# A change to a kernel

A Trainium2 kernel in raw Bass. Each change is traced through the code before it is run; then its result is given, and at the end why.

## The inputs

From the reference program:

~~~python
D_MODEL = 1024
BATCH = 1
SEQ = 256
DEPTH = 2
N_MIXERS = 2
N_RG_LAYERS = (DEPTH + 1) // 2
N_NSA_LAYERS = DEPTH // 2
RMS_EPS = 1e-6
D_FF = 4 * D_MODEL
D_RNN = D_MODEL
RG_BLOCKS = 4
RG_BLOCK_W = D_RNN // RG_BLOCKS
CONV_W = 4
RG_C = 8.0
N_HEADS = 16
HEAD_DIM = D_MODEL // N_HEADS
N_KV_GROUPS = 4
HEADS_PER_GROUP = N_HEADS // N_KV_GROUPS
CMP_LEN = 32
CMP_STRIDE = 16
CMP_RATIO = CMP_LEN // CMP_STRIDE
SLC_LEN = 64
N_SELECT = 16
WINDOW = 512
Q_BLOCK = 128
Q_COLS = N_HEADS * HEAD_DIM
KV_COLS = N_KV_GROUPS * HEAD_DIM
GATE_COLS = 3 * N_HEADS
NSA_IN_COLS = Q_COLS + 6 * KV_COLS + GATE_COLS
ALIBI_MAX = 8.0
NEG_INF = -1e30
FORCE_BONUS = 1e4
CHUNK = 64
N_A = DEPTH // 2
N_B = DEPTH - N_A
ALPHA = (2.0 * DEPTH) ** 0.25
BETA = (8.0 * DEPTH) ** -0.25
A_HEAD_DIM = 64
A_HEADS = D_MODEL // A_HEAD_DIM
LORA_W = 64
LORA_A = 64
LORA_G = 128
GN_EPS = 64e-5
B_HEAD_DIM = 64
B_HEADS = D_MODEL // (2 * B_HEAD_DIM)
SUBLN_EPS = 1e-5
REL_BUCKETS = 32
REL_MAX_DIST = 128
def setup_inputs(seed=0):
    out = dict(first_inputs(seed))
    for name, value in second_inputs(seed + 1).items():
        if name != "x":
            out[name + "_2"] = value
    return out
def setup_inputs(seed=0):
    import zlib
    import numpy as np
    out = dict(_drawn_inputs(seed))
    spreads = {}
    factors = {'norm_mix': 4.052,
     'norm_final': 2.861,
     'rg_b_a': 8.0,
     'rg_b_x': 8.0,
     'nsa_b_gate': 51.377,
     'nsa_pe_k': 60.474,
     'nsa_pe_v': 39.862,
     'a_w1_2': 5.345,
     'a_w2_2': 5.247,
     'a_a0_2': 6.697,
     'a_lnx_g_2': 16.612,
     'a_lnx_b_2': 44.118,
     'b_lam_2': 3.976,
     'b_subln_g_2': 5.523,
     'norm_ffn': 3.864}
    for name, (base, spread) in spreads.items():
        noise = np.random.default_rng([zlib.crc32(name.encode()), seed]).standard_normal(out[name].shape)
        drawn = base * np.exp(spread * noise) if base else spread * noise
        out[name] = __import__('jax').numpy.asarray(drawn.astype(out[name].dtype))
    for name, factor in factors.items():
        out[name] = (out[name] * factor).astype(out[name].dtype)
    return out
~~~

## The kernel

This version passes the check below. Parts that the changes do not touch are left out, as marked.

~~~python
import math
from contextlib import ExitStack
import concourse.bass as bass
import numpy as np
from concourse import mybir
P = 128
D = 1024
T = 256
NC = D // P
FF = 4 * D
TILE = 4096
RING = 3
# ... lines 13 to 23 left out
CH = 64
NT = T // CH
# ... lines 26 to 57 left out
CONST_COLS = [("dist", T), ("cmp_bias", 2 * 2 * 8 * NCMP), ("cmp_valid", 2), ("ident", P), ("mean_d", P),
              ("mean_head", P), ("head", 30), ("seg", T), ("gram_mask", 2 * CH), ("inv_mask", LEVELS * CH),
# ... lines 60 to 67 left out
TURN, BANK, USE = {}, [], []
def _turns(name, n, first=None):
    TURN[name] = len(BANK)
# ... lines 71 to 114 left out
for _n, _w in [("w_k", 4), ("w_h", 1), ("a_h", 1), ("g_h", 1), ("w_z", 4), ("a_z", 4), ("kk", 1), ("g_z", 4), ("kk_b", 4),
               ("w_r", 4), ("w_v", 4), ("bonus", 4), ("vt", 4), ("gram_b", 8), ("gram_l", 4), ("bt", 4),
               ("gram_k", 8), ("kt", 4)]:
# ... lines 118 to 121 left out
for _t in range(NT):
    _turns(("wkv", _t), 4 if _t < NT - 1 else 3)
# ... lines 124 to 137 left out
        _turns(("subln", (_u - 5) // 2), 1)
_mixer_turns(3)
_mlp_turns(3)
TURN_OF = {"rg_x0": ("rg_x0", 1), "rg_x1": ("rg_x1", 1), "rg_gates": ("rg_gates", 7), "rg_y0": ("rg_y", 1),
           "rg_y1": ("rg_y", 3), "rg_o0": (("acc", 1, (1, 0)), 0), "rg_o1": (("acc", 1, (1, 1)), 0),
           "nsa_c": ("c_in", 1), "nsa_q0": ("q", 1), "nsa_q1": ("q", 3), "nsa_w1": ("c_hid", 0), "nsa_k": ("k", 1),
           "nsa_v": ("v", 1), "nsa_o0": (("acc", 3, (1, 0)), 0), "nsa_o1": (("acc", 3, (1, 1)), 0),
           "rw_k0": ("w_k", 1), "rw_k1": ("w_k", 3), "rw_lora": ("g_z", 3), "rw_r0": ("w_r", 1), "rw_r1": ("w_r", 3),
           "rw_v0": ("w_v", 1), "rw_v1": ("w_v", 3), "rw_o0": (("acc", 5, (1, 0)), 0), "rw_o1": (("acc", 5, (1, 1)), 0),
           "da_q0": ("da_q", 1), "da_q1": ("da_q", 3), "da_k0": ("da_k", 1), "da_k1": ("da_k", 3),
           "da_v0": ("da_v", 1), "da_v1": ("da_v", 3), "da_o0": (("acc", 7, (1, 0)), 0), "da_o1": (("acc", 7, (1, 1)), 0)}
def build(nc, weights, params, consts, rows, heads, t5, x_in, out):
    f32 = mybir.dt.float32
    f32r = mybir.dt.float32r
    bf16 = mybir.dt.bfloat16
    ALU = mybir.AluOpType
    ACT = mybir.ActivationFunctionType
    AX = mybir.AxisListType
    ctx = ExitStack()
    with ctx:
        def sb(name, shape, dt=f32):
            return ctx.enter_context(nc.sbuf_tensor(name, shape, dt))
        ring_at = (nc.sbuf_base + 31) // 32 * 32
        ring = sb("ring", [P, RING, TILE])
        work_at = (nc.sbuf_base + 31) // 32 * 32
        work = sb("work", [P, 17, NC * T])
        x = sb("x", [P, 2, D])
        par = sb("par", [P, NPARAM])
        con_at = (nc.sbuf_base + 31) // 32 * 32
        con = sb("con", [P, NCONST])
        small = sb("small", [P, 640])
        nst = sb("nst", [P, 20 * 2 * NORMS])
        zeros = sb("zeros", [P, P], bf16)
        def over(name, i, shape):
            return nc.alloc_sbuf_tensor_at(name, shape, f32r, offset=work_at + 4 * NC * T * i)
        psum = ctx.enter_context(nc.psum_tensor("psum", [P, 8, 512], f32))
        tv_dram = nc.dram_tensor("t5_bias", [8, 384], f32, kind="Internal").ap()
        low = nc.alloc_sbuf_tensor_at("w_low", [P, RING, TILE], f32r, offset=ring_at)
        high = over("w_high", 0, [P, 2, TILE])
        act_split = over("act_split", 4, [P, NC, 2, T])
        act_raw = work[:, 4:6, :].rearrange("p a f -> p (a f)").rearrange("p (c s t) -> p c s t", c=NC, s=2)
        JUNK, XN = 14, 15
        spread_at = (con_at + 4 * (T + 2 * 2 * 8 * NCMP + 2 - D)) // 32 * 32
        spread = nc.alloc_sbuf_tensor_at("spread", [16, D], f32, offset=spread_at)
        scales = work[:, 16, :].rearrange("p (r d) -> p r d", r=2)
        up_split = over("up_split", 6, [P, 4, 2, T])
        up_relu = work[:, 7, 0:1024].rearrange("p (m t) -> p m t", m=4)
        up_sq = work[:, 7, 1024:2048].rearrange("p (m t) -> p m t", m=4)
        up_relu_tokens = work[:, 7, 0:1024].rearrange("p (h f) -> p h f", h=2)
        up_sq_tokens = work[:, 7, 1024:2048].rearrange("p (h f) -> p h f", h=2)
        RG_H, RG_XC, RG_R, RG_I, RG_A, RG_U, RG_Y = 6, 8, 11, 12, 13, 14, 15
        rg_xp = work[:, 6:8, :].rearrange("p a f -> p (a f)")[:, 0:NC * (T + 3)].rearrange("p (c t) -> p c t", c=NC)
        xc_split = over("xc_split", 9, [P, NC, 2, T])
        xc_raw = work[:, 9:11, :].rearrange("p a f -> p (a f)").rearrange("p (c s t) -> p c s t", c=NC, s=2)
        NSA_Q = 6
        nsa_k = work[:, 7, 0:1024].rearrange("p (b c t) -> p b c t", b=2, c=2)
        nsa_v = work[:, 7, 1024:2048].rearrange("p (k b g d) -> p k b g d", k=2, b=2, g=4)
        nsa_bias = work[:, 8:10, :].rearrange("p a f -> p (a f)").rearrange("p (u k) -> p u k", u=16)
        c_in = work[:, 13, 0:1024].rearrange("p (v c t) -> p v c t", v=2, c=2)
        c_s = work[:, 13, 1024:1024 + 480].rearrange("p (a n) -> p a n", n=NCMP)
        c_blocks = work[:, 12, 0:2 * CMP_LEN * 2 * NCMP].rearrange("p (v l n) -> p v l n", v=2, l=CMP_LEN)
        c_p = work[:, 10, 0:1024].rearrange("p (h q j n) -> p h q j n", h=2, q=2, j=8)
        c_pT = work[:, 10, 1024:2048].rearrange("p (h c t) -> p h c t", h=2, c=2)
        nsa_s = work[:, 11:14, :].rearrange("p a f -> p (a f)").rearrange("p (u q b k) -> p u q b k", u=6, q=2, b=2)
        nsa_pT = work[:, 14:16, :].rearrange("p a f -> p (a f)")[:, 0:3072].rearrange("p (u b t) -> p u b t", u=4, b=2)
        gate_split = over("gate_split", 14, [P, 2, NC * 48])
        gate_rows = work[0:48, 15, 0:T]
        c_v = small[:, 0:256].rearrange("p (h c d) -> p h c d", h=2, c=2)
        c_hid = small[:, 256:256 + 4 * NCMP].rearrange("p (v n) -> p v n", v=2)
        c_k = small[:, 320:320 + 2 * NCMP]
        gates = small[:, 352:448].rearrange("p (q b h) -> p q b h", q=2, b=3)
        SM_MAX, SM_SUM, SM_FAC, SM_CMAX, SM_CSUM = 448, 472, 496, 520, 576
        SM_NLAM, SM_GSUB, SM_LAM, SM_BGATE, SM_SP = 560, 562, 564, 566, 568
# ... lines 211 to 217 stand in the diff
        def units(i):
            return work[:, i, :].rearrange("p (c n t) -> p c n t", c=NC, n=NT)
        rw_y = units(RW_Y)
        rw_ar = work[:, 4:6, :].rearrange("p a f -> p (a f)").rearrange("p (c n a t) -> p c n a t", c=NC, n=NT, a=2)
        rw_gk = work[:, 2:4, :].rearrange("p a f -> p (a f)").rearrange("p (c n t) -> p c n t", c=NC, n=NT)
        rw_gb = work[:, 8:10, :].rearrange("p a f -> p (a f)").rearrange("p (c n t) -> p c n t", c=NC, n=NT)
        rw_s = work[:, RW_X, 0:512].rearrange("p (c i) -> p c i", c=NC)
        rw_g = work[:, RW_X, 512:1024].rearrange("p (c i) -> p c i", c=NC)
        rw_u = work[:, RW_X, 1024:1536].rearrange("p (c i) -> p c i", c=NC)
        head_rstd = small[0:16, 0:T]
        lora_h = small[:, 0:512].rearrange("p (a t) -> p a t", a=2)
        rw_pc = small[:, 512:544].rearrange("p (c n) -> p c n", c=NC)
        DA_Q, DA_K, DA_V, DA_O, DA_SQ = 6, 7, 8, 14, 15
        da_v = work[:, DA_V, :].rearrange("p (k f) -> p k f", k=2)
        da_bias = work[:, 9:11, :].rearrange("p a f -> p (a f)")[:, 0:3072].rearrange("p (h k) -> p h k", h=8)
        da_flipped = work[:, 11:13, :].rearrange("p a f -> p (a f)")[:, 0:3072].rearrange("p (h k) -> p h k", h=8)
        da_s = work[:, 11:13, :].rearrange("p a f -> p (a f)")[:, 0:3072].rearrange("p (u s k) -> p u s k", u=4, s=2)
        da_pT = work[:, 13, 0:768].rearrange("p (u t) -> p u t", u=2)
        da_rstd = work[:, 13, 768:768 + 1024].rearrange("p (i t) -> p i t", i=2)
        tv_rows = work[:, 12, 0:384]
        t5_onehot = work[0:32, 13, 0:384]
        sems = {}
        def sig(name):
            if name not in sems:
                sems[name] = ctx.enter_context(nc.semaphore(name))
            return sems[name]
        slot_full = [sig(f"slot_full{i}") for i in range(RING)]
        bank_filled = sig("bank_filled")
        bank_taken = [sig(f"bank_taken{i}") for i in range(8)]
        params_in = sig("params_in")
        x_loaded = [sig(f"x_loaded{th}") for th in range(2)]
        weights_high, weights_split = sig("weights_high"), sig("weights_split")
        def col(name, i=0, n=1):
            at, w = PARAM_AT[name]
            return par[:, at + i:at + i + n]
        def cst(name, parts=slice(0, P)):
            at, w = CONST_AT[name]
            return con[parts, at:at + w]
        def buf(i, n=1):
            return work[:, i:i + n, :].rearrange("p a f -> p (a f)")
        def chunks(i):
            return work[:, i, :].rearrange("p (c t) -> p c t", c=NC)
        def view(ap, pattern):
            return bass.AP(ap.tensor, ap.offset, [list(ap.ap[0])] + [list(d) for d in pattern])
        def bank(q, n=512):
            return psum[:, BANK[q], 0:n]
        def bank2(q, a=2):
            return psum[:, BANK[q], :].rearrange("p (a t) -> p a t", a=a)
        def half(i):
            return slice(64 * i, 64 * i + 64)
        def xt(th, n):
            return x[:, th, 512 * n:512 * n + 512]
        def read_out(eng, q):
            eng.wait_ge(bank_taken[BANK[q]], USE[q] + 1)
        def tile_done(eng, name):
            if name[0:2] == "up":
                layer, b = name[2:].split("_")
                eng.wait_ge(bank_filled, TURN[("up", int(layer), int(b))] + (4 if int(b) else 3))
            elif name[0:4] == "down":
                layer, b = (int(i) for i in name[4:].split("_"))
                if b < FBLOCKS - 1:
                    eng.wait_ge(sig("down_done"), (FBLOCKS - 1) * layer + b + 1)
                else:
                    eng.wait_ge(bank_filled, ACC[2 * layer + 2][(1, 1)] + 1)
            elif name == "rw_lora":
                eng.wait_ge(bank_filled, TURN["g_z"] + 4)
            else:
                turn, i = TURN_OF[name]
                eng.wait_ge(bank_filled, TURN[turn] + i + 1)
        class Count:
            def __init__(self, eng):
                self.eng, self.n, self.last = eng, {}, None
            def done(self, ins, name):
                self.n[name] = self.n.get(name, 0) + 1
                self.last = name
                ins.then_inc(sig(name), 1)
            def taken(self, ins, q):
                self.last = f"bank_taken{BANK[q]}"
                self.n[self.last] = USE[q] + 1
                ins.then_inc(bank_taken[BANK[q]], 1)
# ... lines 298 to 322 left out
        def _(pe):
# ... lines 324 to 358 left out
            def project(name, q, src, ready=None, warm=0, beside=None):
                w_hi, w_lo = split_tile(name)
                for m in range(4):
# ... lines 362 to 365 left out
                    for k in range(NC):
# ... lines 367 to 371 left out
                        last = product(bank2(q + m // 2)[:, m % 2, :], w_hi[:, at:at + P], w_lo[:, at:at + P],
# ... lines 373 to 377 left out
            def project_whole(name, q, src, ready=None, warm=0):
                w = whole_tile(name)
                for m in range(4):
# ... lines 381 to 384 left out
                    for k in range(NC):
                        if m == 0 and ready:
                            ready(k)
                        last = mm(bank2(q + m // 2)[:, m % 2, :], w[:, k * 512 + m * P:k * 512 + m * P + P],
# ... lines 389 to 516 left out
            for blk in range(4):
                pe.wait_ge(sig("xc_split"), blk + 1)
                for g in range(2):
                    q = TURN["rg_gates"] + 2 * blk + g
                    open_bank(q)
                    for m in range(2):
                        for k in range(2):
                            at = ((g * 4 + blk) * 2 + k) * 256 + m * P
                            last = product(bank2(q)[:, m, :], w_hi[:, at:at + P], w_lo[:, at:at + P],
# ... lines 526 to 696 left out
            def lora_down(q0, w, at, rows, hid, hid_turn):
                read_out(pe, hid_turn)
                for m in range(NC):
# ... lines 700 to 702 left out
                    last = mm(bank2(q)[:, m % 2, :], w[rows, at + m * P:at + m * P + P], hid,
# ... lines 704 to 722 left out
            def head_spread(q0):
                for c in range(NC):
# ... lines 725 to 727 left out
                    last = mm(bank2(q)[:, c % 2, :], spread[:, c * P:c * P + P], head_rstd, start=True, stop=True)
                    if c % 2:
                        last.then_inc(bank_filled, 1)
            def per_unit(q, c0, fn, width):
                open_bank(q)
                for c in range(c0, c0 + 512 // (NT * width)):
                    for tc in range(NT):
                        for hf in range(2):
                            at = ((c - c0) * NT + tc) * width
# ... lines 737 to 783 left out
            for i in range(4):
                per_unit(TURN["bt"] + i, 2 * i, swap(chunks(RW_B)), CH)
            for c in range(NC):
                per_unit(TURN["gram_k"] + c, c, lambda hf, c, tc: (
                    chunks(RW_K)[hf, c, tc * CH:tc * CH + CH],
                    rw_ar[hf, c, tc, :, :].rearrange("p a t -> p (a t)")), 2 * CH)
            for i in range(4):
                per_unit(TURN["kt"] + i, 2 * i, swap(chunks(RW_K)), CH)
            for l in range(1, LEVELS):
                pe.wait_ge(sig("inv_masked"), l)
                for i in range(4):
# ... lines 795 to 797 left out
                    else:
                        pe.wait_ge(sig("inv_first"), 2)
                    per_unit(TURN[("inv_t", l)] + i, 2 * i, lambda hf, c, tc: (
                        units(RW_LM)[hf, c, tc, :], units(RW_X)[hf, c, tc, :]), CH)
                for i in range(4):
                    read_out(pe, TURN[("inv_t", l)] + i)
                    if l < LEVELS - 1:
                        per_unit(TURN[("inv_xy", l)] + 2 * i, 2 * i, lambda hf, c, tc: (
                            rw_y[hf, c, tc, :], units(RW_T1)[hf, c, tc, :]), CH)
                        per_unit(TURN[("inv_xy", l)] + 2 * i + 1, 2 * i, lambda hf, c, tc: (
                            units(RW_T1)[hf, c, tc, :], rw_y[hf, c, tc, :]), CH)
                    else:
                        per_unit(TURN[("inv_xy", l)] + i, 2 * i, lambda hf, c, tc: (
                            units(RW_T1)[hf, c, tc, :], rw_y[hf, c, tc, :]), CH)
            for i in range(4):
                read_out(pe, TURN[("inv_xy", LEVELS - 1)] + i)
                read_out(pe, TURN["vt"] + i)
                read_out(pe, TURN["bt"] + i)
                read_out(pe, TURN["kt"] + i)
            for c in range(NC):
                read_out(pe, TURN["gram_k"] + c)
            for tc in range(NT):
# ... lines 820 to 831 left out
                heads(q, [lambda hf, c: (rw_gk[hf, c, tc, 0:CH], units(RW_VT)[hf, c, tc, :])]
# ... lines 833 to 836 left out
                heads(q + 2, [lambda hf, c: (rw_u[hf, c, :], rw_gb[hf, c, tc, CH:2 * CH]),
                              lambda hf, c: (units(RW_VT)[hf, c, tc, :], rw_gk[hf, c, tc, CH:2 * CH])]
                      + [lambda hf, c: (rw_s[hf, c, :], rw_ar[hf, c, tc, 1, :])] * (tc > 0))
                if tc < NT - 1:
                    heads(q + 3, [lambda hf, c: (units(RW_BT)[hf, c, tc, :], rw_u[hf, c, :]),
                                  lambda hf, c: (units(RW_KT)[hf, c, tc, :], units(RW_VT)[hf, c, tc, :])])
            read_out(pe, TURN[("wkv", NT - 1)] + 2)
# ... lines 844 to 913 left out
        def _(act):
# ... lines 915 to 917 left out
            def filled(q):
                act.wait_ge(bank_filled, q + 1)
# ... lines 920 to 941 left out
            def acts_high(i, th, n):
                q = TR[i][(th, n)]
                filled(q)
                done(A(act_split[:, 4 * n:4 * n + 4, 0, P * th:P * th + P], bank2(q, 4), ACT.Copy), "acts_high")
            def norm(i, next_tile=None):
                def out(th):
                    for n in range(2):
                        if i == 4:
                            q = TR[4][(th, n)]
                            filled(q)
                            taken(A(chunks(RW_X8)[:, 4 * n:4 * n + 4, P * th:P * th + P], bank2(q, 4), ACT.Copy), q)
# ... lines 953 to 981 left out
            def mlp(layer, next_tile):
# ... lines 983 to 986 left out
                def first_high(th):
                    q = TURN[("up", layer, 0)] + 1 + 2 * th
                    filled(q)
                    done(A(up_split[:, :, 0, P * th:P * th + P], bank2(q, 4), ACT.Copy), "first_high")
# ... lines 991 to 1018 left out
            def conv_in(i):
                q = TURN[f"rg_x{i // 2}"] + i % 2
                filled(q)
                taken(A(rg_xp[:, 2 * i:2 * i + 2, 3:3 + T], bank2(q), ACT.Copy), q)
# ... lines 1023 to 1039 left out
            for blk in range(4):
                for g, (dst, bias) in enumerate(((RG_R, "b_a"), (RG_I, "b_x"))):
                    q = TURN["rg_gates"] + 2 * blk + g
                    filled(q)
                    for m in range(2):
                        c = 2 * blk + m
                        ins = A(chunks(dst)[:, c, :], bank2(q)[:, m, :], ACT.Sigmoid, bias=col(bias, c))
# ... lines 1047 to 1061 left out
            for i in range(3):
                q = TURN["rg_y"] + i
                filled(q)
                taken(A(chunks(RG_Y)[:, 2 * i:2 * i + 2, :], bank2(q), ACT.Gelu_apprx_tanh), q)
# ... lines 1066 to 1069 left out
            taken(A(chunks(RG_Y)[:, 6:8, :], bank2(q), ACT.Gelu_apprx_tanh), q)
# ... lines 1071 to 1084 left out
            for kv in range(2):
                q = TURN["c_in"] + kv
                filled(q)
                taken(A(c_in[:, kv, :, :], bank2(q), ACT.Copy), q)
# ... lines 1089 to 1092 left out
            def queries(i):
                q = TURN["q"] + i
                filled(q)
                taken(A(chunks(NSA_Q)[:, 2 * i:2 * i + 2, :], bank2(q), ACT.Copy, scale=DH ** -0.5), q)
# ... lines 1097 to 1110 left out
            for i in range(2):
                q = TURN["k"] + i
                filled(q)
                taken(A(nsa_k[:, i, :, :], bank2(q), ACT.Copy), q)
# ... lines 1115 to 1143 left out
            for i in range(4):
                q = TURN["w_k"] + i
                filled(q)
                taken(A(chunks(RW_K)[:, 2 * i:2 * i + 2, :], bank2(q), ACT.Copy), q)
# ... lines 1148 to 1160 left out
            def sigmoids(name, dst, bias):
                for c in range(NC):
                    q = TURN[name] + c // 2
                    filled(q)
                    ins = A(chunks(dst)[:, c, :], bank2(q)[:, c % 2, :], ACT.Sigmoid, bias=col(bias, c))
# ... lines 1166 to 1175 left out
            for i in range(4):
                q = TURN["g_z"] + i
                filled(q)
                taken(A(chunks(RW_G)[:, 2 * i:2 * i + 2, :], bank2(q), ACT.Copy), q)
# ... lines 1180 to 1187 left out
            def receptance(i):
                q = TURN["w_r"] + i
                filled(q)
                taken(A(chunks(RW_R)[:, 2 * i:2 * i + 2, :], bank2(q), ACT.Copy), q)
# ... lines 1192 to 1198 left out
            for i in range(4):
                q = TURN["w_v"] + i
                taken(A(chunks(RW_V)[:, 2 * i:2 * i + 2, :], bank2(q), ACT.Copy), q)
            act.wait_ge(sig("decayed"), 4)
            for name, dst in (("vt", RW_VT), ("bt", RW_BT), ("kt", RW_KT)):
# ... lines 1204 to 1207 left out
            for l in range(1, LEVELS):
                for i in range(4):
                    q = TURN[("inv_t", l)] + i
                    filled(q)
                    taken(A(buf(RW_T1)[:, i * 512:i * 512 + 512], bank(q), ACT.Copy), q)
                if l < 5:
                    split("rw_o0", [l - 1])
            for tc in range(NT):
# ... lines 1216 to 1236 left out
            def feature_major(name, dst, i, scale=1.0):
                q = TURN[name] + i
                filled(q)
                taken(A(chunks(dst)[:, 2 * i:2 * i + 2, :], bank2(q), ACT.Copy, scale=scale), q)
# ... lines 1241 to 1295 left out
        def _(dve):
# ... lines 1297 to 1299 left out
            def filled(q):
                dve.wait_ge(bank_filled, q + 1)
# ... lines 1302 to 1313 left out
            def add_in(i, th, n):
                q = ACC[i][(th, n)]
                filled(q)
                if i < 5:
                    taken(V.tensor_tensor(xt(th, n), xt(th, n), bank(q), ALU.add), q)
                else:
                    taken(V.scalar_tensor_tensor(xt(th, n), xt(th, n), ALPHA, bank(q), ALU.mult, ALU.add), q)
                    settle()
                    step(V.bn_stats(stat(i, th, 6 * n, 6), xt(th, n)))
            def stats(i, th):
                v, r = stat(i, th, 14), stat(i, th, 15)
                if i < 5:
                    dve.wait_ge(sig("norm_sq"), 4 * i + (4 if th else 2 if i % 2 == 0 else 3))
                    step(V.scalar_tensor_tensor(v, stat(i, th, 0), D * RMS_EPS, stat(i, th, 1), ALU.add, ALU.add))
                else:
# ... lines 1329 to 1331 left out
                    step(V.tensor_scalar(v, stat(i, th, 13), LN_EPS, None, ALU.add))
# ... lines 1333 to 1338 left out
            def apply(i, th):
                dve.wait_ge(sig("norm_rstd"), 2 * i + th + 1)
                for n in range(2):
# ... lines 1342 to 1346 left out
                    else:
                        settle()
                        ins = V.scalar_tensor_tensor(xt(th, n), xt(th, n), stat(i, th, 15), scales[:, 1, f],
                                                     ALU.mult, ALU.add)
                    done(ins, "out_ready" if i == 8 else "normed")
            def acts_low(i, th, n):
# ... lines 1353 to 1355 left out
                taken(V.tensor_tensor(act_split[:, c, 1, t], bank2(q, 4), act_split[:, c, 0, t].bitcast(f32),
# ... lines 1357 to 1391 left out
            def mlp(layer, next_tile):
# ... lines 1393 to 1396 left out
                def first_low(th):
# ... lines 1398 to 1400 left out
                    taken(V.tensor_tensor(up_split[:, :, 1, t], bank2(q, 4), up_split[:, :, 0, t].bitcast(f32),
# ... lines 1402 to 1443 left out
            step(V.tensor_scalar(s1, sp, 2.0, None, ALU.add))
# ... lines 1445 to 1451 left out
            step(V.tensor_scalar(s3, s2, 1.0 / 17, 1.0 / 15, ALU.mult, ALU.add))
            settle()
            for k in (13, 11, 9, 7, 5, 3, 1):
                step(V.tensor_tensor(s3, s3, s2, ALU.mult))
                settle()
                step(V.tensor_scalar(s3, s3, 1.0 / k, None, ALU.add))
# ... lines 1458 to 1461 left out
            step(V.scalar_tensor_tensor(sp8, s3, 16.0, s4, ALU.mult, ALU.add))
            settle()
            done(V.tensor_scalar(nsp8, sp8, -1.0, None, ALU.mult), "sp_done")
            def conv(i):
                read_out(dve, TURN[f"rg_x{i // 2}"] + i % 2)
                for c in (2 * i, 2 * i + 1):
                    ins = V.tensor_scalar(chunks(RG_XC)[:, c, :], rg_xp[:, c, 3:3 + T], col("conv_w", 24 + c),
                                          col("conv_b", c), ALU.mult, ALU.add)
                step(ins)
                for j in (2, 1, 0):
                    settle()
                    for c in (2 * i, 2 * i + 1):
                        xc = chunks(RG_XC)[:, c, :]
                        ins = V.scalar_tensor_tensor(xc, rg_xp[:, c, j:j + T], col("conv_w", 8 * j + c), xc,
                                                     ALU.mult, ALU.add)
# ... lines 1477 to 1493 left out
            for i in range(2):
# ... lines 1495 to 1498 left out
                done(V.scalar_tensor_tensor(buf(RG_U)[:, s], buf(RG_R)[:, s], 1.0, buf(RG_U)[:, s],
                                            ALU.add, ALU.mult), "rg_sq")
# ... lines 1501 to 1504 left out
            for i in range(2):
# ... lines 1506 to 1509 left out
                for c in range(4 * i, 4 * i + 4):
                    ins = V.tensor_tensor_scan(chunks(RG_H)[:, c, :], chunks(RG_A)[:, c, :], chunks(RG_U)[:, c, :],
                                               0.0, ALU.mult, ALU.add)
# ... lines 1513 to 1541 left out
            for kv in range(2):
                read_out(dve, TURN["c_in"] + kv)
                for c in range(2):
                    src = view(c_in[:, kv, c, :], [[1, CMP_LEN], [CMP_STRIDE, NCMP]])
                    pe_l = view(col("pe", kv * CMP_LEN), [[1, CMP_LEN], [0, NCMP]])
                    ins = V.tensor_tensor(c_blocks[:, kv, :, c * NCMP:(c + 1) * NCMP], src, pe_l, ALU.add)
# ... lines 1548 to 1552 left out
            step(V.tensor_scalar(nlam, nlam, -LAMBDA_INIT, None, ALU.add))
# ... lines 1554 to 1567 left out
            taken(V.tensor_scalar(small[:, 352:448], bank(q, 96), 1.0, 0.5, ALU.add, ALU.mult), q)
            def logits(j):
# ... lines 1570 to 1573 left out
                for th in range(2):
                    nk = P * (th + 1)
                    for hf in range(2):
# ... lines 1577 to 1579 left out
                        for br in range(2):
                            at = SM_MAX + (u % 6) * 4 + th * 2 + br
                            ins = V.tensor_tensor_reduce(nsa_s[:, u % 6, th, br, 0:nk], bank2(q)[:, br, 0:nk],
                                                         nsa_bias[:, u, T - nk:T], -1.0, MASKED, ALU.add, ALU.min,
# ... lines 1584 to 1596 left out
            def compressed_logits():
                for hf in range(2):
# ... lines 1599 to 1601 left out
                    taken(V.tensor_tensor(s, bank(q, 256).rearrange("p (a n) -> p a n", n=16)[:, :, 0:NCMP],
                                          cst("cmp_bias").rearrange("p (h a n) -> p h a n", h=2, n=NCMP)[:, hf, :, :],
                                          ALU.add), q)
# ... lines 1605 to 1608 left out
            def compressed_probs():
                dve.wait_ge(sig("c_exp"), 1)
                step(V.tensor_reduce(csum, c_s, AX.X, ALU.add))
# ... lines 1612 to 1661 left out
            def mix(i, dst, name):
                for c in range(NC):
                    ins = V.scalar_tensor_tensor(dst(c), chunks(RW_XX)[:, c, :], col("mu", 8 * i + c),
                                                 chunks(RW_X8)[:, c, :], ALU.mult, ALU.add)
# ... lines 1666 to 1680 left out
            mix(3, lambda c: v_raw[:, c, 1, :], "v_raw")
            settle()
            for i in range(4):
                read_out(dve, TURN["w_z"] + i)
                for c in (2 * i, 2 * i + 1):
                    ins = V.tensor_tensor_scan(chunks(RW_LC)[:, c, :], cst("seg"), chunks(RW_SIG)[:, c, :], 0.0,
                                               ALU.mult, ALU.add)
            done(ins, "log_decay")
            settle()
            done(V.tensor_tensor(buf(RW_SIG), buf(RW_LC), buf(RW_SIG), ALU.subtract), "log_decay")
            for i in range(4):
                values_low(act_split, act_raw, i, "r_high", "r_split")
            read_out(dve, TURN["kk"])
            step(V.tensor_scalar(head_rstd, head_rstd, 1e-12, None, ALU.max))
            settle()
            done(V.reciprocal(head_rstd, head_rstd), "kk_recip")
            split("rw_r0")
            for i in range(4):
                q = TURN["kk_b"] + i
                kk = buf(RW_KK)[:, 512 * i:512 * i + 512]
                filled(q)
                taken(V.tensor_tensor(kk, kk, bank(q), ALU.mult), q)
            for i in range(4):
                values_low(v_split, v_raw, i, "v_high", "v_split")
            for i in range(4):
                read_out(dve, TURN["a_z"] + i)
            for c in range(NC):
                ins = V.tensor_scalar(chunks(RW_TMP)[:, c, :], chunks(RW_B)[:, c, :], -1.0, col("k_a", c),
                                      ALU.add, ALU.mult)
            step(ins)
            settle()
            step(V.scalar_tensor_tensor(buf(RW_K), buf(RW_TMP), 1.0, buf(RW_K), ALU.add, ALU.mult))
            for i in range(4):
                read_out(dve, TURN["kk_b"] + i)
            step(V.tensor_tensor(buf(RW_B), buf(RW_B), buf(RW_KK), ALU.mult))
            split("rw_r1")
            split("rw_v0")
            def units_of(i):
                return work[:, i, :].rearrange("p (u t) -> p u t", t=CH)
            ar = work[:, 4:6, :].rearrange("p a f -> p (a f)").rearrange("p (u a t) -> p u a t", a=2, t=CH)
            settle()
            for i in range(4):
                read_out(dve, TURN["w_r"] + i)
            for c in range(NC):
                ins = V.scalar_tensor_tensor(chunks(RW_TMP)[:, c, :], chunks(RW_R)[:, c, :], col("r_k", c),
                                             chunks(RW_K)[:, c, :], ALU.mult, ALU.mult)
            done(ins, "rk_prod")
            split("rw_v1")
            dve.wait_ge(sig("decay_prev"), 1)
            done(V.scalar_tensor_tensor(ar[:, :, 0, :], units_of(RW_KK), -1.0, units_of(RW_SIG), ALU.mult, ALU.mult),
                 "decayed")
            dve.wait_ge(sig("decay_p"), 1)
            done(V.tensor_tensor(ar[:, :, 1, :], units_of(RW_R), units_of(RW_P), ALU.mult), "decayed")
            step(V.tensor_copy(rw_pc, units(RW_P)[:, :, :, CH - 1:CH].rearrange("p c n o -> p c (n o)")))
            settle()
            dve.wait_ge(sig("decay_inv"), 1)
            done(V.tensor_tensor(buf(RW_B), buf(RW_B), buf(RW_LC), ALU.mult), "decayed")
            done(V.tensor_tensor(buf(RW_K), buf(RW_K), buf(RW_LC), ALU.mult), "decayed")
            settle()
            filled(TURN["vt"] + 3)
            for i in range(4):
                s = slice(512 * i, 512 * i + 512)
                q = TURN["bonus"] + i
                filled(q)
                taken(V.scalar_tensor_tensor(buf(RW_V)[:, s], bank(q), float(DH), buf(RW_V)[:, s],
                                             ALU.mult, ALU.mult), q)
            gram_mask = view(cst("gram_mask"), [[0, NT], [1, 2 * CH]])
            for c in range(NC):
                q = TURN["gram_b"] + c
                filled(q)
                taken(V.tensor_tensor(rw_gb[:, c, :, :], bank2(q, NT), gram_mask, ALU.mult), q)
            for i in range(4):
                q = TURN["gram_l"] + i
# ... lines 1754 to 1763 stand in the diff
            for c in range(NC):
# ... lines 1765 to 1775 stand in the diff
                    x8 = units_of(RW_X)[:, 8 * i:8 * i + 8, :]
                    y8 = y_u[:, 8 * i:8 * i + 8, :]
                    if both:
                        q = TURN[("inv_xy", l)] + 2 * i
                        filled(q + 1)
                        taken(V.tensor_tensor(x8, x8, bank2(q, 8), ALU.add), q)
                        q += 1
                    else:
                        q = TURN[("inv_xy", l)] + i
                        filled(q)
                    taken(V.tensor_tensor(y8, y8, bank2(q, 8), ALU.add), q)
                if both:
                    split("rw_o0", [l - 1])
            for tc in range(NT):
                if tc < NT - 1:
                    q = TURN[("wkv", tc)] + 3
                    filled(q)
                    s = rw_s.rearrange("p c i -> p (c i)")
                    if tc:
                        taken(V.tensor_tensor(s, s, bank(q), ALU.add), q)
                    else:
                        taken(V.tensor_copy(s, bank(q)), q)
                    settle()
                    done(V.tensor_tensor(rw_s, rw_s, view(rw_pc[:, :, tc:tc + 1], [[NT, NC], [0, CH]]), ALU.mult),
                         "state_next")
                    settle()
                for c in (2 * tc, 2 * tc + 1):
                    v, g = chunks(RW_V)[:, c, :], chunks(RW_G)[:, c, :]
                    read_out(dve, TURN["g_z"] + c // 2)
                    step(V.scalar_tensor_tensor(v, v, col("lnx_b", c), g, ALU.add, ALU.mult))
                    settle()
                    step(V.tensor_scalar(g, g, col("lnx_g", c), None, ALU.mult))
            for i in range(4):
                q = TURN["gn_m"] + i
                filled(q)
                y = buf(RW_YO)[:, 512 * i:512 * i + 512]
                taken(V.tensor_tensor(y, y, bank(q), ALU.subtract), q)
            for i in range(4):
                y = buf(RW_YO)[:, 512 * i:512 * i + 512]
                dve.wait_ge(sig("gn_sq"), i + 1)
                step(V.tensor_tensor(y, y, buf(RW_G)[:, 512 * i:512 * i + 512], ALU.mult))
            q = TURN["gn_v"]
            filled(q)
            taken(V.tensor_scalar(head_rstd, psum[0:16, BANK[q], 0:T], 1.0 / DH, GN_EPS, ALU.mult, ALU.add), q)
            settle()
            done(V.reciprocal(head_rstd, head_rstd), "gn_recip")
            def gn_out(i):
                q = TURN["gn_b"] + i
                c = slice(2 * i, 2 * i + 2)
                filled(q)
                y = chunks(RW_YO)[:, c, :]
                taken(V.tensor_tensor(y, y, bank2(q), ALU.mult), q)
                settle()
                done(V.tensor_tensor(act_raw[:, c, 1, :], y, chunks(RW_V)[:, c, :], ALU.add), "y_raw")
            gn_out(0)
            for i in range(4):
                if i < 3:
                    gn_out(i + 1)
                values_low(act_split, act_raw, i, "y_high", "y_split")
            split("rw_o1")
            norm(5, "up2_0")
            mlp(2, "da_v0")
            norm(6)
            for name in ("da_v1", "da_q0", "da_q1", "da_k0", "da_k1", "da_o0"):
                split(name)
            for i in range(6):
                q = TURN["bias"] + i
                filled(q)
                taken(V.tensor_copy(buf(9, 2)[:, 512 * i:512 * i + 512], bank(q)), q)
                settle()
            V.memset(da_bias[0:64, :, 64:128], -MASKED)
            step(V.memset(da_bias[0:64, :, 320:384], -MASKED))
            step(V.tensor_scalar(small[:, SM_GSUB:SM_GSUB + 1], col("subln_g"), 1.0 - LAMBDA_INIT, None, ALU.mult))
            settle()
            for u in range(15):
                if u < 8:
                    if u >= 4:
                        filled(TURN[("dpT", u - 4)])
                    for sub in range(2):
# ... lines 1855 to 1857 left out
                        taken(V.tensor_tensor(s, bank(q, 384), da_bias[:, u, :], ALU.add), q)
                        settle()
                        at = SM_MAX + (u % 4) * 4 + sub * 2
                        V.tensor_reduce(small[:, at:at + 1], s[:, 0:P], AX.X, ALU.max)
                        step(V.tensor_reduce(small[:, at + 1:at + 2], s[:, P:P + T], AX.X, ALU.max))
                        settle()
                        done(V.tensor_scalar(small[:, at:at + 2], small[:, at:at + 2], -1.0, None, ALU.mult),
                             "da_logits")
                if 1 <= u <= 8:
                    v = u - 1
                    dve.wait_ge(sig("da_probs"), 2 * v + 2)
                    at = SM_SUM + (v % 4) * 4
                    step(V.reciprocal(small[:, at:at + 4], small[:, at:at + 4]))
                    settle()
                    step(V.tensor_scalar(small[:, at + 2:at + 4], small[:, at + 2:at + 4], nlam, None, ALU.mult))
                    for th in range(2):
                        s = da_s[:, v % 4, 0, P * th:P + T * th]
                        ins = V.tensor_scalar(s, s, small[:, at + th:at + th + 1], None, ALU.mult)
                    step(ins)
                    settle()
                    for th in range(2):
                        s = da_s[:, v % 4, 0, P * th:P + T * th]
                        ins = V.scalar_tensor_tensor(s, da_s[:, v % 4, 1, P * th:P + T * th],
                                                     small[:, at + 2 + th:at + 3 + th], s, ALU.mult, ALU.add)
                    done(ins, "da_mixed")
                if 6 <= u <= 12 and u % 2 == 0:
                    i = (u - 6) // 2
                    q = TURN[("subln", i)]
                    filled(q)
                    r = da_rstd[:, i % 2, :]
                    taken(V.tensor_scalar(r, bank(q), float(D // P), SUBLN_EPS, ALU.mult, ALU.add), q)
                    settle()
                    done(V.reciprocal(r, r), "da_recip")
                if u >= 8 and u % 2 == 0:
                    i = (u - 8) // 2
                    c = slice(2 * i, 2 * i + 2)
                    dve.wait_ge(sig("da_rstd"), i + 1)
                    done(V.scalar_tensor_tensor(act_raw[:, c, 1, :], chunks(DA_O)[:, c, :],
                                                small[:, SM_GSUB:SM_GSUB + 1],
                                                da_rstd[:, i % 2, :].rearrange("p (a t) -> p a t", a=2),
                                                ALU.mult, ALU.mult), "o_raw")
                    values_low(act_split, act_raw, i, "o_high", "o_split")
            split("da_o1")
            norm(7, "up3_0")
            mlp(3, None)
            norm(8)
        @block.gpsimd
        def _(pool):
            def load_rows(i):
                at, n = ROW_AT[i], 1 if i < 5 else 2
                pool.dma_start(scales[:, 0:n, :].rearrange("p r d -> p (r d)"),
                               bass.AP(rows.tensor, at * D, [[0, P], [1, n * D]])).then_inc(sig("rows_in"), 16)
            def next_rows(i):
                pool.wait_ge(sig("normed"), 4 * i)
                load_rows(i)
            next_rows(1)
            read_out(pool, TURN["tv"])
            pool.dma_start(tv_dram, tv_rows[0:8, :]).then_inc(sig("tv_stored"), 16)
            pool.wait_ge(sig("tv_stored"), 16)
            next_rows(2)
            pool.wait_ge(bank_filled, TURN[("up", 0, 2)])
            for u in range(16):
                head = (2 * (u // 8) + u % 2) * 4 + u // 2 % 4
                nc.gpsimd.tensor_scalar(nsa_bias[:, u, :], cst("dist"), -slope(head), None,
                                        ALU.mult).then_inc(sig("bias_done"), 1)
            next_rows(3)
            for u in range(16):
                if u % 2 == 0:
                    pool.wait_ge(sig("factors"), u // 2 + 1)
                for th in range(2):
                    nk = P * (th + 1)
                    at = SM_FAC + (u % 6) * 4 + th * 2
                    s = nsa_s[:, u % 6, th, :, 0:nk]
                    nc.gpsimd.tensor_tensor(s, s, view(small[:, at:at + 2], [[1, 2], [0, nk]]),
                                            ALU.mult).then_inc(sig("probs_scaled"), 1)
            next_rows(4)
# ... lines 1934 to 1941 stand in the diff
                m = cst("inv_mask")[:, l * CH:l * CH + CH]
                nc.gpsimd.tensor_tensor(lm, gb_u[:, :, 0, :], view(m, [[0, 32], [1, CH]]),
                                        ALU.mult).then_inc(sig("inv_masked"), 1)
            pool.wait_ge(bank_filled, TURN[("wkv", NT - 2)] + 4)
            load_rows(5)
            next_rows(6)
            for at, off, n in ((0, P, P), (P, 0, T)):
                src = bass.AP(tv_dram.tensor, off, [[1, P], [384, 8], [1, n]])
                pool.dma_start(da_flipped[:, :, at:at + n], src).then_inc(sig("bias_in"), 16)
            next_rows(7)
            next_rows(8)
def _tiles(w):
    return [w[:, i * 512:i * 512 + 512].reshape(8, P, 512).transpose(1, 0, 2).reshape(P, TILE)
            for i in range(w.shape[1] // 512)]
def _down(w):
    return [w[i * 512:i * 512 + 512].reshape(4, P, D).transpose(1, 0, 2).reshape(P, TILE)
            for i in range(w.shape[0] // 512)]
def _mlp(up, down):
    return [t for pair in zip(_tiles(up), _down(down)) for t in pair]
def _cols(v):
    return np.asarray(v).reshape(-1, P).T
def _pad(a, w):
    out = np.zeros((P, w), np.float32)
    out[:a.shape[0], :a.shape[1]] = a
    return out
def _head_order():
    return [(2 * (j // 4) + hf) * 4 + j % 4 for j in range(8) for hf in range(2)]
def _consts():
    c = {}
    p = np.arange(P)[:, None]
    k = np.arange(T)[None, :]
    d = p + P - k
    c["dist"] = np.where(d >= 0, d, MASKED)
    n = np.arange(NCMP)
    bias = np.zeros((P, 2, 2, 8, NCMP))
    for hf in range(2):
        for th in range(2):
            for j in range(8):
                dd = p + P * th - (n * CMP_STRIDE + CMP_LEN - 1)[None, :]
                bias[:, hf, th, j] = np.where(dd >= 0, -slope((2 * (j // 4) + hf) * 4 + j % 4) * dd, -MASKED)
    c["cmp_bias"] = bias.reshape(P, -1)
    c["cmp_valid"] = np.concatenate([p >= CMP_LEN - 1, p + P >= CMP_LEN - 1], 1)
    c["ident"] = np.eye(P)
    c["mean_d"] = np.full((P, P), 1.0 / D)
    c["mean_head"] = np.kron(np.eye(2), np.full((DH, DH), 1.0 / DH))
    c["head"] = np.where(np.arange(30)[None, :] - 14 == p // DH, 1.0, 0.0)
    c["seg"] = np.broadcast_to(np.arange(T) % CH != 0, (P, T))
    s, t = (p % CH), np.arange(CH)[None, :]
    c["gram_mask"] = np.concatenate([s < t, s <= t], 1)
    c["inv_mask"] = np.concatenate([(s < t) & (s >> (l + 1) == t >> (l + 1)) & (s >> l != t >> l)
                                    for l in range(LEVELS)], 1)
    c["inv_mask0"] = (s > t) & (s >> 1 == t >> 1)
    c["diag"] = s == t
    c["flip"] = np.eye(P)[::-1]
    rel = np.arange(384) - 255
    a = np.abs(rel)
    nf = np.maximum(a, 1).astype(np.float32)
    large = 8 + (np.log(nf / np.float32(8)) / np.float32(math.log(16.0)) * np.float32(8)).astype(np.int32)
    bucket = np.where(rel > 0, 16, 0) + np.where(a < 8, a, np.minimum(large, 15))
    t5 = (np.arange(32)[:, None] == bucket[None, :]).astype(np.float32)
    return np.concatenate([np.asarray(c[name], np.float32).reshape(P, w) for name, w in CONST_COLS], 1), t5
def _weights(i):
    t = []
    w = i["rg_w_in"][0]
    t += _tiles(w[:, D:])
    gates = np.stack([i["rg_w_a"][0], i["rg_w_x"][0]]).reshape(2, 4, 2, P, 256)
    t.append(gates.transpose(3, 0, 1, 2, 4).reshape(P, TILE))
    t += _tiles(w[:, :D])
    t += _tiles(i["rg_w_out"][0]) + _mlp(i["mlp_w_up"][0], i["mlp_w_down"][0])
    w = i["nsa_w_in"][0]
    order = np.concatenate([np.arange(h * DH, h * DH + DH) for h in _head_order()])
    kv = [w[:, D + b * 256:D + b * 256 + 256] for b in range(6)]
    t += _tiles(np.concatenate([kv[3], kv[5]], 1))
# ... lines 2015 to 2055 left out
def kernel(**inputs):
# ... lines 2057 to 2060 left out
    arrays = {"weights": _weights(i), "params": _params(i), "consts": consts, "rows": _rows(i),
              "heads": np.kron(np.eye(HEADS, dtype=np.float32), np.ones((1, DH), np.float32)), "t5": t5,
# ... lines 2063 to 2070 left out
~~~

## The check

Each version is built for the chip and then run in the instruction-level simulator with its race detector on. The run must end, and the outputs must be finite and agree with the reference within bounds. A version can fail by a data race, a semaphore race, a deadlock, NaN or inf, wrong values, a read of memory that it has not written, or a refusal by the build. The simulator fills memory that was never written with NaN and refuses most reads of bytes that still belong to an earlier tile. The race detector takes semaphore waits and drains, with what follows from them, as order. Queue order serves between TensorE's matmuls and transposes, except in the row-tile case below; on another engine it does not order a compute instruction's write after an earlier compute instruction's read, whatever the distance. It also counts as data races, when nothing orders them, two engines on one PSUM bank and 32-partition quadrant, reads included; two matmuls from different row tiles of one tiling mode into one bank and quadrant; and two Pool instructions in which different Q7 cores both read or both write the same 16 partitions, the cores being counted from each operand's start partition. A wait on an engine's compute instruction covers its earlier compute instructions. Most reads of SBUF or PSUM bytes last written under another tensor's name are refused, padding included.

## Change 1, to the kernel above

~~~diff
--- before.py
+++ after.py
@@ -211,7 +211,7 @@
         RW_MIX_K, RW_MIX_W, RW_MIX_A, RW_MIX_G = 4, 5, 6, 7
         RW_X8, RW_XX, RW_K, RW_KK, RW_SIG, RW_B, RW_G, RW_R, RW_TMP = 8, 9, 10, 11, 12, 13, 14, 15, 16
         RW_V, RW_VT, RW_P, RW_LC = 6, 7, 8, 9
-        RW_X, RW_BT, RW_T1, RW_KT, RW_LM, RW_Y = 11, 12, 15, 16, 10, 13
+        RW_X, RW_BT, RW_T1, RW_KT, RW_LM, RW_Y = 11, 12, 10, 16, 15, 13
         RW_YO, RW_TMP2 = 10, 15
         v_split = over("v_split", 6, [P, NC, 2, T])
         v_raw = work[:, 6:8, :].rearrange("p a f -> p (a f)").rearrange("p (c s t) -> p c s t", c=NC, s=2)
@@ -1754,10 +1754,6 @@
                 filled(q)
                 taken(V.tensor_tensor(units_of(RW_X)[:, 8 * i:8 * i + 8, :], bank2(q, 8),
                                       view(cst("inv_mask0"), [[0, 8], [1, CH]]), ALU.mult), q)
-            for c in range(NC):
-                q = TURN["gram_k"] + c
-                filled(q)
-                taken(V.tensor_tensor(rw_gk[:, c, :, :], bank2(q, NT), gram_mask, ALU.mult), q)
             y_u = units_of(RW_Y)
             gb_u = work[:, 8:10, :].rearrange("p a f -> p (a f)").rearrange("p (u a t) -> p u a t", a=2, t=CH)
             eye = view(cst("diag"), [[0, 32], [1, CH]])
@@ -1765,11 +1761,15 @@
                 read_out(dve, TURN["gram_b"] + c)
             for i in range(4):
                 read_out(dve, TURN["gram_l"] + i)
+            done(V.tensor_tensor(units_of(RW_X), units_of(RW_X), eye, ALU.add), "inv_first")
             step(V.tensor_tensor(y_u, gb_u[:, :, 0, :], view(cst("inv_mask"), [[0, 32], [1, CH]]), ALU.mult))
             settle()
-            done(V.tensor_tensor(units_of(RW_X), units_of(RW_X), eye, ALU.add), "inv_first")
             done(V.tensor_tensor(y_u, y_u, eye, ALU.add), "inv_first")
             settle()
+            for c in range(NC):
+                q = TURN["gram_k"] + c
+                filled(q)
+                taken(V.tensor_tensor(rw_gk[:, c, :, :], bank2(q, NT), gram_mask, ALU.mult), q)
             for l in range(1, LEVELS):
                 both = l < LEVELS - 1
                 for i in range(4):
@@ -1934,8 +1934,7 @@
             pool.dma_start(spread[:, :], heads).then_inc(sig("spread_in"), 16)
             gb_u = work[:, 8:10, :].rearrange("p a f -> p (a f)").rearrange("p (u a t) -> p u a t", a=2, t=CH)
             lm = work[:, RW_LM, :].rearrange("p (u t) -> p u t", t=CH)
-            pool.wait_ge(sig("inv_first"), 2)
-            pool.wait_ge(bank_filled, TURN["kt"] + 4)
+            pool.wait_ge(sig("inv_first"), 1)
             for l in range(1, LEVELS):
                 if l > 1:
                     pool.wait_ge(bank_filled, TURN[("inv_t", l - 1)] + 4)
~~~

### Trace

1. The diff, hunk by hunk.
   - Constants: RW_T1 moves from work slot 15 to 10, and RW_LM from 10 to 15. RW_X=11, RW_BT=12, RW_KT=16 and RW_Y=13 stay.
   - Vector, first part: the eight `gram_k` evacuations into `rw_gk` (slots 2:4) leave their place before the `y_u` lines.
   - Vector, second part: the X+eye `inv_first` increment moves before the `y_u` masking. The `gram_k` evacuations return after the second `inv_first`.
   - Pool: `inv_first` wait falls from 2 to 1, and the wait `bank_filled >= TURN["kt"] + 4` goes.

2. Slot 15 previously holds RW_R. Does Pool's first `lm` write overtake a reader? The last printed readers are Vector's `rk_prod` product and `ar[:, :, 1, :]` product. Both precede the X+eye instruction that makes `inv_first` 1, and a wait on an engine's compute instruction covers its earlier compute instructions. PE reads the product from RW_TMP (16) or `rw_ar` (4:6) in the printed lines. For l=2, Pool waits for `("inv_t", 1)` + 4, so PE has finished with the l=1 mask product; l=3 and up repeat this. The removed `kt` wait protected slot 10 (RW_K), which Pool no longer writes. Closed.

3. Pool at `inv_first` 1 also reads `gb_u[:, :, 0, :]`. Vector wrote it in the `gram_b` loop, before the `read_out` waits and the first increment. Vector's concurrent `y_u` masking only reads the same bytes. Ordered. All `inv_first` increments are Vector's, so the value 1 can only mean X+eye.

4. Slot 10 previously holds RW_K, which PE reads in `gram_k` and `kt`. ACT writes T1 there only after `filled(q)` with q = `("inv_t", 1)` + i. PE issues those after all `kt` products, and the Trainium skill's TensorE page says matmuls start and complete in program order. For l=2, PE's `inv_xy` reads of T1 at l=1 precede the new `inv_t` fill. Closed.

5. The moved evacuation: which waits went with it? Before, the last trip c=7 ran `filled(TURN["gram_k"] + 7)` ahead of every `y_u` write. The turn list gives the PE order: `gram_b` 8, `gram_l` 4, `bt` 4, `gram_k` 8, `kt` 4. So that wait also proved all four `bt` turns filled.

6. Does anything in `bt` use slot 13? RW_B is 13 and RW_Y is 13. PE runs `per_unit(TURN["bt"] + i, 2 * i, swap(chunks(RW_B)), CH)` for i=0..3, reading all eight chunks of slot 13. Vector now writes the whole slot with `step(V.tensor_tensor(y_u, gb_u[:, :, 0, :], ...))`.

7. What is Vector's strongest wait before that write? With L = TURN["gram_l"], the `gram_l` loop ends at `filled(L + 3)`, meaning `bank_filled >= L + 4`. `bt` occupies turns L+4 to L+7, so its completion needs `bank_filled >= L + 8`. The wait falls short by four turns. The `read_out` calls for `gram_b` and `gram_l` wait on Vector's own takings, and the `settle` calls concern Vector's own instructions. Neither names a `bt` turn. The earlier `filled(TURN["vt"] + 3)` is weaker still.

8. Can bank reuse supply the order backwards? `open_bank` makes PE wait for takings before it fills, which orders PE after Vector, never Vector after `bt`. Even if some `bt` turn must wait for the last `gram_l` taking, that leaves its matmuls free to run beside the `y_u` write. ACT's evacuation of `bt` goes to slot 12 and no Vector wait on it stands in this stretch. The second `y_u` write, adding `eye`, has the same gap. The suspicion stands: PE reads B while Vector overwrites it with the masked gram.

9. Does the move create a cycle? X+eye and the masking need no turn beyond `gram_l`. The `gram_k` takings then run in turn order, and PE's `inv_first >= 2` wait comes after all `kt` turns. Vector supplies both increments without waiting for `gram_k`. No cycle appears.

10. X and Y dependencies on Vector: X's masked writes are covered by the `gram_l` `read_out` calls. The `settle` after the `y_u` step covers the later `y_u` addition. The later in-loop updates have `filled` on `inv_xy`. `rw_gk` is still read by PE only after `read_out(pe, TURN["gram_k"] + c)`. These close.

11. The slot moves and Pool waits hold. The decisive fault is the lost implied wait on `bt`: a write-after-read on slot 13 between Vector and PE, unordered on every schedule. Values might also be corrupted, but the race detector should report it first. The forecast is a data race.

Verdict before the run: it fails with a data race (chance of passing: 4 in 100).

### Result

The version failed with a data race.

~~~text
RaceCondition: Single-core race (core 0)
WRITE(work) without proper synchronization with prior op READ(work) which is PE instruction #4615, but this WRITE is only synchronized with PE instructions through #4614.
Prior Instruction I-5563 :  PE Matmult wait:S[bank_taken4]>=41 out=[dt.float32@psum_set+2048:[[4096, 64], [1, 64]]] in=[dt.float32@con_set+1984:[[2176, 64], [1, 64]], dt.float32@work_set+26624:[[34816, 64], [1, 64]]] start_tensor_calc=True stop_tensor_calc=True tile_size=(64, 64) tile_position=(0, 0) 
Current Instruction I-14007 : DVE TensorTensor out=[dt.float32@work_set+26624:[[34816, 128], [1, 2048]]] in=[dt.float32@work_set+16384:[[34816, 128], [128, 32], [1, 64]], dt.float32@con_set+1536:[[2176, 128], [0, 32], [1, 64]]] op=AluOpType.mult  update:S[vector_step]++1
  Fil
~~~

## Trying a fix

Steps 5 to 8 found it: the DVE write I-14007 at work+26624, slot 13, reaches PE only through #4614, while I-5563, PE #4615, still reads `RW_B` into psum+2048, bank 4. The repair must supply `bank_filled >= TURN["bt"] + 4` before the first `y_u` write.

~~~diff
--- before.py
+++ after.py
@@ -1763,4 +1763,5 @@
                 read_out(dve, TURN["gram_l"] + i)
             done(V.tensor_tensor(units_of(RW_X), units_of(RW_X), eye, ALU.add), "inv_first")
+            filled(TURN["bt"] + 3)
             step(V.tensor_tensor(y_u, gb_u[:, :, 0, :], view(cst("inv_mask"), [[0, 32], [1, CH]]), ALU.mult))
             settle()
~~~

The wait counts all four `bt` turns, after the last PE read of slot 13. It stands after X+eye, so Pool keeps its early start. A deadlock is the new risk, but `bt` needs only takings of earlier turns, and Vector has made its own by then; `gram_k` stays outside the wait. Slots 10 and 15 could hide a second race in left-out ACT lines, though the printed waits order them. A pass is likely. Chance of passing: 90 in 100.

The patched version passed the check.

The run confirms the cure in the simulator; the patched version was not run on a chip. The first `y_u` write covers the whole slot, so four `bt` turns are needed order, and only the two `y_u` writes beside them are given up. The forecast's "last PE read of slot 13" is false: PE later reads `rw_y[hf, c, tc, :]` there; the last read of `RW_B` is meant. That `bt` needs only earlier takings rests on left-out bank lines.

## Why change 1 failed

The deciding rule, from the check's race detector, is that a write needs synchronization with an earlier read on another engine. Before the change, `filled(TURN["gram_k"] + 7)` in the moved loop protected the `y_u` write. The Trainium skill's architecture overview says engines run in parallel and calls unsynced access to the same memory a real hazard. A chip could therefore feed masked gram values into `bt`; whether timing hides this is not run.

The trace in hindsight. The forecast was right. Steps 5 to 8 decided it and hold: the moved loop carried the only printed Vector wait that covered `bt` ahead of the `y_u` writes, leaving L + 4 against the needed L + 8.

Some steps rested partly on left-out lines. For step 2, the PE matmul that reads the RW_TMP product is not printed. For step 9, the PE `inv_first` wait is printed only in its else branch. For step 8, the body of `open_bank` is not printed; the message shows the PE matmul waiting on `bank_taken4`.

The patched version passed with the slot exchange and Pool's `inv_first` wait of 1 unchanged, which settles those doubts for the simulator, and likewise the absence of a deadlock. The second `y_u` write named in step 8 is covered there by the same new wait.

To carry over. When an evacuation loop moves below a write on the same engine, list which earlier PE turns its `bank_filled` waits also proved complete, and, where the write's buffer is an operand of one of those turns, check that another wait still orders the write after that turn. Here a wait for `gram_k` had been guarding the slot that `bt` reads.
